# A change to a kernel

A Trainium2 kernel in Tile. Each change is traced through the code before it is run; then its result is given, and at the end why.

## The inputs

From the reference program:

~~~python
D_MODEL = 1024
BATCH = 1
SEQ = 512
DEPTH = 1
D_PLE = 256
M_HEADS = 4
M_QK = 128
M_V = 256
M_WIDTH = M_HEADS * M_V
M_CHUNK = 64
CONV_W = 4
A_HEADS = 8
A_DH = 64
A_WIDTH = A_HEADS * A_DH
IDX_HEADS = 8
IDX_DH = 64
TOPK_MAX = 256
Q_BLOCK = 128
REL_BUCKETS = 32
REL_MAX_DIST = 128
D_MIX = M_WIDTH + A_WIDTH
EPS = 1e-6
PROJ_SIZES = [
    M_HEADS * M_QK,
    M_HEADS * M_QK,
    M_WIDTH,
    M_WIDTH,
    M_WIDTH,
    2 * M_HEADS,
    A_WIDTH,
    A_WIDTH,
    A_WIDTH,
    A_WIDTH,
    IDX_HEADS * IDX_DH,
    IDX_DH,
    IDX_HEADS,
]
PROJ_TOTAL = int(sum(PROJ_SIZES))
SPLIT_POINTS = [int(v) for v in np.cumsum(PROJ_SIZES)[:-1]]
SSD_EXPAND = 2
D_INNER = SSD_EXPAND * D_MODEL
SSD_HEAD_DIM = 64
SSD_HEADS = D_INNER // SSD_HEAD_DIM
SSD_GROUPS = 4
SSD_HEADS_PER_GROUP = SSD_HEADS // SSD_GROUPS
SSD_STATE = 128
SSD_CONV = 4
SSD_CHUNK = 128
SSD_CONV_DIM = D_INNER + 2 * SSD_GROUPS * SSD_STATE
MLA_HEADS = 16
MLA_Q_LORA = 256
MLA_KV_LORA = 128
def setup_inputs(seed=0):
    out = dict(first_inputs(seed))
    for name, value in second_inputs(seed + 1).items():
        if name != "x":
            out[name + "_2"] = value
    return out
def setup_inputs(seed=0):
    import zlib
    import numpy as np
    out = dict(_drawn_inputs(seed))
    spreads = {}
    factors = {'norm_mix_g_2': 3.398,
     'conv_ssd_b_2': 10.887,
     'ssd_norm_g_2': 19.447,
     'q_a_norm_g_2': 8.0,
     'kv_a_norm_g_2': 8.0,
     'q_norm_g_2': 8.0,
     'k_norm_g_2': 8.0,
     'gate_b_2': 8.0,
     'norm_ffn_g_2': 11.264,
     'conv_ffn_b_2': 12.658,
     'd_skip_2': 61.916}
    for name, (base, spread) in spreads.items():
        noise = np.random.default_rng([zlib.crc32(name.encode()), seed]).standard_normal(out[name].shape)
        drawn = base * np.exp(spread * noise) if base else spread * noise
        out[name] = __import__('jax').numpy.asarray(drawn.astype(out[name].dtype))
    for name, factor in factors.items():
        out[name] = (out[name] * factor).astype(out[name].dtype)
    return out
~~~

## The kernel

This version passes the check below. Parts that the changes do not touch are left out, as marked.

~~~python
import math
from contextlib import ExitStack
import numpy as np
import concourse.bass as bass
import concourse.tile as tile
from concourse import mybir
F32 = mybir.dt.float32
F32R = mybir.dt.float32r
I32 = mybir.dt.int32
AF = mybir.ActivationFunctionType
OP = mybir.AluOpType
AX = mybir.AxisListType
PSUM = bass.MemoryType.PSUM
DRAM = bass.MemoryType.DRAM
S = 512
D = 1024
NB = 4
EPS = 1e-6
NEG = -1.0e30
class Net:
    def __init__(self, ctx, tc, A, out, tap=None):
        self.ctx, self.tc, self.nc, self.A, self.out = ctx, tc, tc.nc, A, out
        self.tap = tap or (lambda name, aps: None)
        self.cp = ctx.enter_context(tc.tile_pool(name="const", bufs=1))
        self.wp = ctx.enter_context(tc.tile_pool(name="w", bufs=3))
        self.xp = ctx.enter_context(tc.tile_pool(name="x", bufs=1))
        self.sp = None
        self.pp = ctx.enter_context(tc.tile_pool(name="p", bufs=1, space=PSUM))
        self.dp = ctx.enter_context(tc.tile_pool(name="d", bufs=1, space=DRAM))
        self.n = 0
        self.bufs = {"xa": 16, "xo": 16}
        self.pools = {"xa": self.xp, "xo": self.xp}
        self.stack = []
    def nm(self, base):
        self.n += 1
        return f"{base}{self.n}"
    def slot(self, tag, dt=F32, cols=512):
        return self.pools[tag].tile([128, cols], dt, name=self.nm(tag), tag=tag, bufs=self.bufs[tag])
    def phase(self, name, bufs):
        g = self.tc.tile_pool(name=name, bufs=1, reuse_waits="tile")
        p = g.__enter__()
        if not self.stack:
            self.sp = p
        self.ip = p
        self.stack.append(g)
        self.bufs.update(bufs)
        for t in bufs:
            self.pools[t] = p
    def end_phase(self):
        self.stack.pop().__exit__(None, None, None)
        self.ip = self.sp
    def small(self, shape, dt=F32, bufs=4, tag=None):
        tag = tag or ("sm" + "x".join(map(str, shape)))
        return self.sp.tile(shape, dt, name=self.nm("sm"), tag=tag, bufs=bufs)
    def bank(self, tag):
        return self.pp.tile([128, 512], F32, name=self.nm("ps"), tag=tag,
                            bufs=4)
    def const(self, shape, dt, name):
        return self.cp.tile(shape, dt, name=name)
    def pc(self, shape, dt, name):
        return self.ip.tile(shape, dt, name=name, tag=name, bufs=1)
    def act(self, out, in_, func=AF.Copy, bias=0.0, scale=1.0, accum=None):
        if func == AF.Copy and not (isinstance(scale, float) and isinstance(bias, float)):
            func = AF.Identity
        self.nc.scalar.activation(out, in_, func, bias=bias, scale=scale, accum_out=accum)
    def stt(self, out, in0, scalar, in1, op0=OP.mult, op1=OP.add, **k):
        self.nc.vector.scalar_tensor_tensor(out, in0, scalar, in1, op0=op0, op1=op1, **k)
    def mm3(self, out, a, b, start, stop):
        ah, al = a
        bh, bl = b
        mm = self.nc.tensor.matmul
        mm(out, ah, bh, start=start, stop=False, skip_group_check=True)
        mm(out, ah, bl, start=False, stop=False, skip_group_check=True)
        mm(out, al, bh, start=False, stop=stop, skip_group_check=True)
    def mm(self, out, a, b, start=True, stop=True):
        self.nc.tensor.matmul(out, a, b, start=start, stop=stop, skip_group_check=True)
    def tr(self, out, in_):
        k = in_.shape[0]
        self.nc.tensor.transpose(out, in_, self.ident[:k, :k])
    def split(self, hi, lo, src, scale=None):
        if scale is None:
            self.act(hi, src)
            self.nc.vector.tensor_tensor(lo, src, hi.bitcast(F32), op=OP.subtract)
        else:
            self.act(hi, src, scale=scale)
            self.stt(lo, src, scale, hi.bitcast(F32), OP.mult, OP.subtract)
    def pair(self, tag):
        return self.slot(tag, F32R), self.slot(tag, F32R)
    def weights(self, parts, k0, nk):
# ... lines 90 to 94 left out
        for w, c0, n in parts:
            ld = w.shape[-1]
            src = bass.AP(tensor=w.tensor, offset=w.offset + k0 * 128 * ld + c0,
# ... lines 98 to 106 left out
    def gemm_tok(self, X, parts, evac, k0=0):
        n = sum(p[2] for p in parts)
        kt = len(X)
        ps = [self.bank("g") for _ in range(NB)]
        gr = self.granules(kt)
        for gi, (k, nk) in enumerate(gr):
            h, l = self.weights(parts, k0 + k, nk)
            for m in range(NB):
                for j in range(nk):
                    xh, xl = X[k + j]
                    c = slice(m * 128, m * 128 + 128)
                    self.mm3(ps[m][:, :n], (xh[:, c], xl[:, c]), (h[:, j, :], l[:, j, :]),
                             gi == 0 and j == 0, gi == len(gr) - 1 and j == nk - 1)
        for m in range(NB):
            evac(m, ps[m][:, :n])
    def gemm_feat(self, X, parts, evac, k0=0):
        n = sum(p[2] for p in parts)
        cols = [(c, min(128, n - c)) for c in range(0, n, 128)]
        kt = len(X)
        ps = [self.bank("g") for _ in cols]
        gr = self.granules(kt)
        for gi, (k, nk) in enumerate(gr):
            h, l = self.weights(parts, k0 + k, nk)
            for i, (c, w) in enumerate(cols):
                for j in range(nk):
                    self.mm3(ps[i][:w, :], (h[:, j, c:c + w], l[:, j, c:c + w]), X[k + j],
                             gi == 0 and j == 0, gi == len(gr) - 1 and j == nk - 1)
        for i, (c, w) in enumerate(cols):
            evac(i, ps[i][:w, :])
# ... lines 136 to 142 left out
        self.ident = self.const([128, 128], F32, "ident")
        v.tensor_scalar(self.ident, jp, 0.0, None, op0=OP.is_equal)
# ... lines 145 to 148 left out
        self.ones = self.const([128, 128], F32, "ones")
# ... lines 150 to 176 left out
    def row_bcast(self, dst, ap, n, off=0):
        self.nc.scalar.dma_start(dst, bass.AP(tensor=ap.tensor, offset=ap.offset + off,
                                              ap=[[0, 128], [1, n]]))
    def rstd(self, sums, n):
        k, g, v = sums.shape[1], self.nc.gpsimd, self.nc.vector
        if k < 4:
            g.tensor_scalar(sums, sums, 1.0 / n, EPS, op0=OP.mult, op1=OP.add)
            g.tensor_tensor(sums, sums, self.mhalf.to_broadcast([128, k]), op=OP.pow)
            return
        w = self.small([128, 2, k])
        h, t = w[:, 0], w[:, 1]
        v.tensor_scalar(sums, sums, 1.0 / n, EPS, op0=OP.mult, op1=OP.add)
        v.tensor_scalar(h, sums, 0.5, None, op0=OP.mult)
        v.tensor_scalar(t.bitcast(I32), sums.bitcast(I32), 1, None, op0=OP.logical_shift_right)
        v.tensor_scalar(sums.bitcast(I32), t.bitcast(I32), -1.0, float(0xdf3759df - 2 ** 32),
                        op0=OP.mult, op1=OP.add)
        for _ in range(3):
            v.tensor_tensor(t, sums, sums, op=OP.mult)
            v.tensor_tensor(t, t, h, op=OP.mult)
            self.stt(sums, t, 1.5, sums, OP.subtract, OP.mult)
    def square_sum(self, acc, src):
        junk = self.sp.tile([128, 512], F32, name=self.nm("junk"), tag="junk", bufs=1)
        n = 1
        for d in src.shape[1:]:
            n *= d
        self.act(junk[:, :n], src, AF.Square, accum=acc)
# ... lines 203 to 206 left out
    def to_feat1(self, src, dst, scale=None):
        ps = self.bank("t")
        for m in range(NB):
            self.tr(ps[:, m * 128:m * 128 + 128], src(m))
        self.split(dst[0], dst[1], ps, scale)
    def softplus(self, out, x, shape):
# ... lines 213 to 226 left out
        self.stt(out, p, 2.0, e, OP.mult, OP.add)
    def conv_feat(self, ps, dst, taps, bias=None):
        n = len(taps)
        self.act(dst, ps, AF.Identity, bias=0.0 if bias is None else bias, scale=taps[-1])
        for j in range(1, n):
            self.stt(dst[:, j:], ps[:, :S - j], taps[n - 1 - j], dst[:, j:], OP.mult, OP.add)
    def block1(self):
        nc, A, v = self.nc, self.A, self.nc.vector
        x, w_in = A["x"], A["w_in"]
        self.phase("b1", {"x": 24, "a": 5, "v": 12, "vf": 2})
# ... lines 237 to 242 left out
        self.cols = self.columns([
            ("norm_in", A["norm_in"], 8), ("conv_w", A["conv_w"], 32), ("m_norm", A["m_norm"], 8),
            ("norm_mix", A["norm_mix_g_2"], 8), ("norm_ffn", A["norm_ffn_g_2"], 8),
            ("ssd_b", A["conv_ssd_b_2"], 24), ("ssd_g", A["ssd_norm_g_2"], 16),
            ("qa_g", A["q_a_norm_g_2"], 2), ("kva_g", A["kv_a_norm_g_2"], 1),
            ("ssd_w", A["conv_ssd_w_2"], 96)])
        C = self.cols
        bg = self.const([128, 8], F32, "bg")
        self.row_bcast(bg, A["b_gate"], 8)
        sq = self.small([128, NB, 2])
        st = self.small([128, NB])
        for m in range(NB):
            for hf in range(2):
                self.square_sum(sq[:, m, hf:hf + 1], rows[m][hf])
            v.tensor_tensor(st[:, m:m + 1], sq[:, m, 0:1], sq[:, m, 1:2], op=OP.add)
            self.rstd(st[:, m:m + 1], D)
            for hf in range(2):
                v.tensor_scalar(rows[m][hf], rows[m][hf], st[:, m:m + 1], None, op0=OP.mult)
        U = [self.pair("xa") for _ in range(8)]
        self.to_feat(rows, C["norm_in"], U)
        ik = self.pair("x")
        gt = self.const([128, NB, 16], F32, "gt")
        def ev_c0(i, ps):
            s0 = self.slot("a")
            self.act(s0[:80], ps)
            for b in (0, 64):
                self.act(ik[0][b:b + 64], ps[:64])
                v.tensor_tensor(ik[1][b:b + 64], ps[:64], ik[0][:64].bitcast(F32), op=OP.subtract)
            pt = self.bank("t")
            for m in range(NB):
                self.tr(pt[:, m * 80:m * 80 + 80], s0[:80, m * 128:m * 128 + 128])
            v.tensor_copy(gt, pt[:, :320].rearrange("p (m c) -> p m c", m=NB)[:, :, 64:80])
        self.gemm_feat(U, [(w_in, 6664, 72), (w_in, 4096, 8)], ev_c0)
# ... lines 276 to 278 left out
        iq = [self.pair("x") for _ in range(4)]
        self.gemm_feat(U, [(w_in, 6152, 512)], lambda i, ps: self.split(iq[i][0], iq[i][1], ps))
# ... lines 281 to 294 left out
        self.gemm_feat(U, [(w_in, 5640, 512)], ev_z)
        self.out_block1(Xo, outs, az)
        self.end_phase()
    def indexer(self, j, iq, ik, iw):
        nc, v = self.nc, self.nc.vector
        W = 128 * (j + 1)
        acc = self.sp.tile([128, W], F32, name=self.nm("mask"), tag=f"mask{j}", bufs=1)
        t = slice(j * 128, j * 128 + 128)
        for h in range(8):
            b = slice((h % 2) * 64, (h % 2) * 64 + 64)
            ps = self.bank("t")
            q = iq[h // 2]
            self.mm3(ps[:, :W], (q[0][b, t], q[1][b, t]), (ik[0][b, :W], ik[1][b, :W]), True, True)
            r = self.slot("a")
            self.act(r[:, :W], ps[:, :W], AF.Relu)
            if h == 0:
                v.tensor_scalar(acc, r[:, :W], iw[:, j, 0:1], None, op0=OP.mult)
            else:
                self.stt(acc, r[:, :W], iw[:, j, h:h + 1], acc)
        nc.gpsimd.affine_select(acc[:, t], acc[:, t], pattern=[[-1, 128]], compare_op=OP.is_ge,
                                fill=-3.0e38, base=0, channel_multiplier=1)
        return acc
    def select(self, acc):
        v = self.nc.vector
        m8 = self.small([128, 8])
        for _ in range(16):
            v.max(m8, acc)
# ... lines 322 to 328 stand in the diff
        nc.scalar.dma_start(oh[:32, :384], A["onehot"])
        rb = self.const([32, 8], F32, "rb")
        nc.scalar.dma_start(rb, A["rel_bias"])
        ps = self.bank("t")
        self.mm(ps[:8, :384], rb, oh[:32, :384])
        g = self.slot("a")
        v.tensor_copy(g[:8, :384], ps[:8, :384])
        gd = self.dp.tile([8, 384], F32, name="gd")
        nc.scalar.dma_start(gd, g[:8, :384])
        self.toep = []
        for h in range(0, 8, 2):
            tf = self.slot("a")
            nc.scalar.dma_start(tf.rearrange("p (a b) -> p a b", a=2),
                                bass.AP(tensor=gd.tensor, offset=gd.offset + h * 384,
                                        ap=[[1, 128], [384, 2], [1, 256]]))
            ps = self.bank("t")
            self.mm(ps, self.flip, tf)
            T = self.slot("x").rearrange("p (a b) -> p a b", a=2)
            v.tensor_copy(T, ps.rearrange("p (a b) -> p a b", a=2))
            nc.gpsimd.affine_select(T[:, :, 128:], T[:, :, 128:], pattern=[[0, 2], [-1, 128]],
                                    compare_op=OP.is_ge, fill=NEG, base=0, channel_multiplier=1)
            self.toep.append(T)
        far = self.const([128, 8], F32, "far")
        nc.scalar.dma_start(far, bass.AP(tensor=A["rel_bias"].tensor, offset=A["rel_bias"].offset + 31 * 8,
                                         ap=[[0, 128], [1, 8]]))
        self.far = far
    def pipeline(self, tasks):
        prev = None
        for first, second in tasks:
            got = first()
            if prev is not None:
                prev[0](prev[1])
            prev = (second, got)
        prev[0](prev[1])
    OFF = (0, 128, 384, 768)
    TOFF = (0, 512, 896, 1152)
    def probs(self, logits):
        nc, v = self.nc, self.nc.vector
        P = self.big("P")
        mx, sm = self.small([128, NB]), self.small([128, NB])
        for j in range(NB):
            o, W = self.OFF[j], 128 * (j + 1)
            logits(j, P[:, o:o + W], mx[:, j:j + 1])
        v.tensor_scalar(mx, mx, -1.0, None, op0=OP.mult)
        for j in range(NB):
            o, W = self.OFF[j], 128 * (j + 1)
            self.act(P[:, o:o + W], P[:, o:o + W], AF.Exp, bias=mx[:, j:j + 1], accum=sm[:, j:j + 1])
        v.reciprocal(sm, sm)
        for j in range(NB):
            o, W = self.OFF[j], 128 * (j + 1)
            nc.gpsimd.tensor_scalar(P[:, o:o + W], P[:, o:o + W], sm[:, j:j + 1], 0.0,
                                    op0=OP.mult, op1=OP.add)
        return P
    def pv(self, P, out, vt, col, first, last):
        H, L = self.big("ph", F32R), self.big("pl", F32R)
        for i in range(NB):
            ps = self.bank("t")
            for j in range(i, NB):
                o = self.OFF[j] + i * 128
                self.tr(ps[:, j * 128:j * 128 + 128], P[:, o:o + 128])
            c = slice(i * 128, 512)
            o = self.TOFF[i]
            if i < NB - 1:
                hi, lo = H[:, o:o + 512 - i * 128], L[:, o:o + 512 - i * 128]
                self.split(hi, lo, ps[:, c])
                vh, vl = vt[i]
                self.mm3(out[:, c], (vh[:, col:col + 128], vl[:, col:col + 128]), (hi, lo),
                         first and i == 0, False)
            else:
                f = self.sp.tile([128, 128], F32, name=self.nm("ptf"), tag="ptf", bufs=2)
                self.act(f, ps[:, c])
                self.mm(out[:, c], vt[i][:, col:col + 128], f, False, last)
    def vtiles(self, tags):
        res = []
        for i in range(NB):
# ... lines 404 to 406 left out
            res.append(ts if i < NB - 1 else ts[0])
        return res
    def vsplit(self, vt, m, src):
        view = lambda t: t.rearrange("p (b c) -> p b c", b=3)[:, 0::2, :]
        if m < NB - 1:
            h, l = view(vt[m][0]), view(vt[m][1])
            self.act(h, src)
            self.nc.vector.tensor_tensor(l, src, h.bitcast(F32), op=OP.subtract)
        else:
            self.act(view(vt[m]), src)
    def dsa_unit(self, hf, U):
        nc, v, A = self.nc, self.nc.vector, self.A
        w_in = A["w_in"]
        qk = [self.pair("x") for _ in range(4)]
        c = hf * 256
        self.gemm_feat(U, [(w_in, 4104 + c, 256), (w_in, 4616 + c, 256)],
                       lambda i, ps: self.split(qk[i][0], qk[i][1], ps, 0.125 if i < 2 else None))
# ... lines 424 to 457 left out
        self.pipeline([(lambda pr=pr, e=e: first(hf * 4 + pr * 2 + e, qk[pr], qk[2 + pr], slice(e * 64, e * 64 + 64)),
                        lambda P, pr=pr, e=e: second(P, pr, e)) for pr in range(2) for e in range(2)])
        return res
    def mgates(self, gt, bg):
# ... lines 462 to 477 left out
        one, F, M = self.slot("a"), self.slot("a"), self.slot("a")
# ... lines 479 to 491 left out
        ps = self.bank("t")
# ... lines 493 to 499 left out
    def mlstm_unit(self, hf, U, Xo):
        nc, v, A, C = self.nc, self.nc.vector, self.A, self.cols
# ... lines 502 to 513 left out
        def ev_v(m, ps):
            hi, lo = (t.rearrange("p (h c) -> p h c", h=2) for t in mv[m])
            src = ps.rearrange("p (h c) -> p h c", h=2)
# ... lines 517 to 522 left out
        def first(e):
# ... lines 524 to 527 left out
            E = self.big("P")
# ... lines 529 to 543 left out
        def second(E, e):
            h = hf * 2 + e
            H, L = self.big("ph", F32R), self.big("pl", F32R)
# ... lines 547 to 571 left out
        self.gemm_tok(U, [(w_in, 2048 + hf * 512, 512)], ev_o)
# ... lines 573 to 576 left out
        self.gemm_tok(U, [(w_in, 3072 + hf * 512, 512)], ev_z)
        for kk in range(4):
            kt = hf * 4 + kk
            Xo[kt] = self.pair("xo")
            self.to_feat1(lambda m: hn[m][:, kk * 128:kk * 128 + 128], Xo[kt], C["m_norm"][:, kt:kt + 1])
    def out_block1(self, Xo, outs, az):
        nc, v, A, C = self.nc, self.nc.vector, self.A, self.cols
        w_out = A["w_out"]
        h = [[None, None] for _ in range(NB)]
        for c in range(2):
# ... lines 587 to 589 left out
            self.gemm_tok(Xo[:8], [(w_out, c * 512, 512)],
                          lambda m, ps: v.tensor_tensor(h[m][c], ps, h[m][c], op=OP.add))
        pr = []
        for m in range(NB):
            t = self.slot("a")
            nc.scalar.dma_start(t[:, :256], A["p"][0, 0, m * 128:m * 128 + 128, :])
            pr.append(t)
        Pt = [self.pair("xo") for _ in range(2)]
        for k in range(2):
            self.to_feat1(lambda m: pr[m][:, k * 128:k * 128 + 128], Pt[k])
        pw = [[None, None] for _ in range(NB)]
        for c in range(2):
# ... lines 602 to 604 left out
            self.gemm_tok(Pt, [(A["w_ple"], c * 512, 512)], ev_p)
        for t in range(4):
            Xo[8 + t] = self.pair("xo")
# ... lines 608 to 610 left out
            v.tensor_tensor(lo, outs[t], hi.bitcast(F32), op=OP.subtract)
        self.tap("Xo2", [a for p in Xo[8:] for a in p])
        Ht = [None] * 8
        for c in range(2):
            self.gemm_tok(Xo[8:], [(w_out, c * 512, 512)],
                          lambda m, ps: v.tensor_tensor(h[m][c], ps, h[m][c], op=OP.add), k0=8)
            for k in range(4 * c, 4 * c + 4):
                Ht[k] = self.pair("xa")
                self.to_feat1(lambda m: h[m][c][:, (k % 4) * 128:(k % 4) * 128 + 128], Ht[k])
        nf = [self.slot("x") for _ in range(2)]
        for c in range(2):
            self.row_bcast(nf[c], A["norm_final"], 512, c * 512)
        sq, st = self.small([128, NB, 2]), self.small([128, NB])
        for c in range(2):
            def ev_g(m, ps):
# ... lines 626 to 628 left out
                v.tensor_tensor(h[m][c], h[m][c], s, op=OP.add)
                self.square_sum(sq[:, m, c:c + 1], h[m][c])
            self.gemm_tok(Ht, [(A["w_ple_gate"], c * 512, 512)], ev_g)
        self.x1 = self.dp.tile([S, D], F32, name="x1")
        s2, st2 = self.small([128, NB, 2]), self.small([128, NB])
        for m in range(NB):
            b = slice(m, m + 1)
            v.tensor_tensor(st[:, b], sq[:, m, 0:1], sq[:, m, 1:2], op=OP.add)
            self.rstd(st[:, b], D)
            for c in range(2):
                self.stt(h[m][c], h[m][c], st[:, b], nf[c], OP.mult, OP.mult)
                self.square_sum(s2[:, m, c:c + 1], h[m][c])
                nc.sync.dma_start(self.x1[m * 128:m * 128 + 128, c * 512:c * 512 + 512], h[m][c])
            v.tensor_tensor(st2[:, b], s2[:, m, 0:1], s2[:, m, 1:2], op=OP.add)
            self.rstd(st2[:, b], D)
        self.tap("x1", [h[m][c] for m in range(NB) for c in range(2)])
        for m in range(NB):
            for c in range(2):
                v.tensor_scalar(h[m][c], h[m][c], st2[:, m:m + 1], None, op0=OP.mult)
        self.U2 = [self.pair("xo") for _ in range(8)]
        self.to_feat(h, C["norm_mix"], self.U2)
        self.tap("U2", [a for p in self.U2 for a in p])
    def block2(self):
        nc, A, v = self.nc, self.A, self.nc.vector
        w2 = A["w_in_2"]
        self.phase("b2", {"a": 5})
        self.ssd_consts()
        U2 = self.U2
        cf = A["conv_ffn_w_2"]
        self.cols.update(self.columns([("ffn_w%d" % t, cf[0, t], 44) for t in range(3)]
                                      + [("ffn_b", A["conv_ffn_b_2"], 44)]))
        self.phase("mla", {"T": 8, "tok": 2, "v": 16, "vf": 3})
        a0 = []
        def ev_a0(m, ps):
            t = self.slot("T")
# ... lines 664 to 686 stand in the diff
        sq = self.small([128, 3, NB])
        for m in range(NB):
            self.square_sum(sq[:, 0, m:m + 1], a0[m][:, 32:288])
            self.square_sum(sq[:, 1, m:m + 1], a0[m][:, 288:416])
            self.square_sum(sq[:, 2, m:m + 1], a0[m][:, 416:448])
        self.rstd(sq[:, 0, :], 256)
        self.rstd(sq[:, 1, :], 128)
        for m in range(NB):
            v.tensor_scalar(a0[m][:, 32:288], a0[m][:, 32:288], sq[:, 0, m:m + 1], None, op0=OP.mult)
            v.tensor_scalar(a0[m][:, 288:416], a0[m][:, 288:416], sq[:, 1, m:m + 1], None, op0=OP.mult)
        lat = [self.pair("xa") for _ in range(3)]
        for k in range(2):
            self.to_feat1(lambda m: a0[m][:, 32 + k * 128:160 + k * 128], lat[k], C["qa_g"][:, k:k + 1])
        self.to_feat1(lambda m: a0[m][:, 288:416], lat[2], C["kva_g"])
        gq, gk = self.pc([128, 96], F32, "gq"), self.pc([128, 96], F32, "gk")
        self.row_bcast(gq, A["q_norm_g_2"], 96)
        self.row_bcast(gk, A["k_norm_g_2"], 96)
        v.tensor_scalar(gq, gq, 96.0 ** -0.5, None, op0=OP.mult)
        rt = self.pc([128, NB, 32], F32, "rt")
        nc.scalar.dma_start(rt, A["rope"].rearrange("(m p) c -> p m c", p=128))
        causal = self.pc([128, 512], F32, "causal")
        v.memset(causal, 0.0)
        nc.gpsimd.affine_select(causal[:, 384:], causal[:, 384:], pattern=[[-1, 128]], compare_op=OP.is_ge,
                                fill=NEG, base=0, channel_multiplier=1)
        def rope(r, nh):
            co, si = (rt[:, :, None, o:o + 16].to_broadcast([128, NB, nh, 16]) for o in (0, 16))
            x1, x2 = r[:, :, :, 0:16], r[:, :, :, 16:32]
            t = self.ip.tile([128, 768], F32, name=self.nm("rtmp"), tag="rtmp", bufs=1)
# ... lines 715 to 720 left out
            g.tensor_tensor(x1, a, b, op=OP.subtract)
            g.tensor_tensor(a, x2, co, op=OP.mult)
            g.tensor_tensor(x2, c, a, op=OP.add)
        kr = self.pc([128, NB, 32], F32, "kr")
# ... lines 725 to 727 left out
        X = [None] * 8
        self.gates = self.dp.tile([S, D], F32, name="gates")
        st = {0: self.mla_batch(0, lat, gq, gk, kr, sq[:, 2, :], rope)}
        def gates(c):
            gb = self.slot("a")
            self.row_bcast(gb[:, :256], A["gate_b_2"], 256, 1024 + c * 256)
            def ev(m, ps):
                t = self.slot("a")[:, :256]
                v.tensor_tensor(t, ps, gb[:, :256], op=OP.add)
                self.act(t, t, AF.Sigmoid)
                nc.sync.dma_start(self.gates[m * 128:m * 128 + 128, c * 256:c * 256 + 256], t)
            self.gemm_tok(U2, [(w2, 6592 + c * 256, 256)], ev)
        def first(h):
            b = h // 4
            tok, vt = st[b]
            got = self.mla_logits(tok, h % 4, causal), vt[h // 2 % 2]
            return got
        def second(got, h):
            P, vt = got
            if h % 2 == 0:
                st["out"] = self.bank("t")
            self.pv(P, st["out"], vt, h % 2 * 64, h % 2 == 0, h % 2 == 1)
            if h % 2 == 1:
                X[h // 2] = self.pair("xa")
                self.split(X[h // 2][0], X[h // 2][1], st["out"])
            b = h // 4
            if h % 4 == 1 and b < 3:
                st[b + 1] = self.mla_batch(b + 1, lat, gq, gk, kr, sq[:, 2, :], rope)
            if h % 2 == 0:
                if h < 14:
                    self.fill_z(U2, h // 2 + 1)
# ... lines 759 to 761 left out
        self.tap("Xm", [a for p in X for a in p])
        self.ymla = self.dp.tile([S, D], F32, name="ymla")
        for c in range(2):
            G = []
            for m in range(NB):
                G.append(self.slot("T"))
# ... lines 768 to 771 left out
            self.gemm_tok(X, [(A["w_mla_proj_2"], c * 512, 512)], ev_y)
    def mla_batch(self, b, lat, gq, gk, kr, sqr, rope):
        nc, A, v = self.nc, self.A, self.nc.vector
# ... lines 775 to 778 left out
        sq = self.small([128, 2, NB, 4])
        def scale(i):
            v.tensor_tensor(t5[:, :, i], t5[:, :, i], sq[:, i, :, :, None].to_broadcast([128, NB, 4, 96]),
                            op=OP.mult)
        def junk():
            return self.sp.tile([128, 512], F32, name=self.nm("junk"), tag="junk", bufs=1)
        def ev_q(m, ps):
            p = ps.rearrange("p (h c) -> p h c", h=4)
            jk = junk()
            self.act(jk[:, :384], ps, AF.Square)
            v.tensor_reduce(sq[:, 0, m], heads(jk[:, :384]), axis=AX.X, op=OP.add)
            v.tensor_tensor(qt[m], p, gq[:, None, :].to_broadcast([128, 4, 96]), op=OP.mult)
        self.gemm_tok(lat[:2], [(A["w_uq_2"], b * 384, 384)], ev_q)
        rope(t5[:, :, 0, :, 64:96], 4)
        self.rstd(sq[:, 0].rearrange("p m h -> p (m h)"), 96)
        scale(0)
        vt = [self.vtiles(("v", "vf")) for _ in range(2)]
        def ev_kv(m, ps):
# ... lines 797 to 799 left out
            self.act(j3, p[:, :, :64], AF.Square)
            v.tensor_reduce(sq[:, 1, m], j3, axis=AX.X, op=OP.add)
            v.tensor_tensor(sq[:, 1, m], sq[:, 1, m], sqr[:, m:m + 1].to_broadcast([128, 4]), op=OP.add)
            k = kt[m]
            v.tensor_tensor(k[:, :, :64], p[:, :, :64], gk[:, None, :64].to_broadcast([128, 4, 64]), op=OP.mult)
            nc.gpsimd.tensor_copy(k[:, :, 64:], kr[:, m:m + 1, :].to_broadcast([128, 4, 32]))
            for pr in range(2):
                self.vsplit(vt[pr], m, p[:, pr * 2:pr * 2 + 2, 64:])
        self.gemm_tok(lat[2:], [(A["w_ukv_2"], b * 512, 512)], ev_kv)
        self.rstd(sq[:, 1].rearrange("p m h -> p (m h)"), 96)
        scale(1)
        return tok, vt
    def mla_logits(self, tok, h, causal):
        tT = []
        for o in (0, 384):
            ps = self.bank("t")
            for m in range(NB):
                self.tr(ps[:96, m * 128:m * 128 + 128], tok[:, m * 768 + o + h * 96:m * 768 + o + h * 96 + 96])
            p2 = self.pair("T")
            self.split(p2[0][:96], p2[1][:96], ps[:96])
            tT.append(p2)
        q, k = tT
        def logits(j, dst, mx):
            W = 128 * (j + 1)
            N = max(W, 256)
            t = slice(j * 128, j * 128 + 128)
            ps = self.bank("t")
            self.mm3(ps[:, :N], (q[0][:96, t], q[1][:96, t]), (k[0][:96, :N], k[1][:96, :N]), True, True)
            self.nc.vector.tensor_tensor_reduce(dst, ps[:, :W], causal[:, 512 - W:], op0=OP.add, op1=OP.max,
# ... lines 829 to 846 stand in the diff
        for m in range(NB):
            s = slice(m * 32, m * 32 + 32)
            self.stt(a[:, s], dt[:, s], -1.0, al, OP.mult, OP.mult)
        for w, t in ((self.upper, ac), (self.ones, at)):
            ps = self.bank("t")
            self.mm(ps[:, :128], w, a)
            v.tensor_copy(t, ps[:, :128])
        v.tensor_tensor(dte, at, ac, op=OP.subtract)
# ... lines 855 to 860 stand in the diff
        self.act(acr[:32], ps[:32])
# ... lines 862 to 879 stand in the diff
            self.conv_feat(ps, t, [C["ssd_w"][:, k * 24 + ct:k * 24 + ct + 1] for k in range(4)],
# ... lines 881 to 905 stand in the diff
        self.row_bcast(gb, self.A["gate_b_2"], 512, c * 512)
        def ev(m, ps):
            t = self.slot("x")
            self.nc.vector.tensor_tensor(t, ps, gb, op=OP.add)
            self.act(t, t, AF.Sigmoid)
            res.append(t)
        self.gemm_tok(U2, [(self.A["w_in_2"], 5568 + c * 512, 512)], ev)
# ... lines 913 to 1031 stand in the diff
        v = self.nc.vector
        for c in range(2):
            def ev(m, ps):
                if g == 0:
                    self.acc[m][c] = self.slot("x")
                    self.act(self.acc[m][c], ps)
                else:
                    v.tensor_tensor(self.acc[m][c], ps, self.acc[m][c], op=OP.add)
            self.gemm_tok(X, [(self.A["w_ssd_proj_2"], c * 512, 512)], ev, k0=4 * g)
    def out_mix(self, gate):
        nc, A, v, C = self.nc, self.A, self.nc.vector, self.cols
        w2 = A["w_in_2"]
        acc = self.acc
        Yt = [None] * 8
        for c in range(2):
            for m in range(NB):
                r = slice(m * 128, m * 128 + 128)
                ym = self.slot("x")
                nc.sync.dma_start(ym, self.ymla[r, c * 512:c * 512 + 512])
                nc.gpsimd.tensor_tensor(acc[m][c], acc[m][c], gate[c][m], op=OP.mult)
                v.tensor_tensor(acc[m][c], acc[m][c], ym, op=OP.add)
            for k in range(4 * c, 4 * c + 4):
                Yt[k] = self.pair("xa")
                self.to_feat1(lambda m: acc[m][c][:, (k % 4) * 128:(k % 4) * 128 + 128], Yt[k])
        self.x2 = self.dp.tile([S, D], F32, name="x2")
        h = [[None, None] for _ in range(NB)]
        sq, st = self.small([128, NB, 2]), self.small([128, NB])
        for c in range(2):
# ... lines 1060 to 1062 left out
            def ev_o(m, ps):
                v.tensor_tensor(h[m][c], ps, h[m][c], op=OP.add)
                self.square_sum(sq[:, m, c:c + 1], h[m][c])
                nc.sync.dma_start(self.x2[m * 128:m * 128 + 128, c * 512:c * 512 + 512], h[m][c])
            self.gemm_tok(Yt, [(A["w_o_2"], c * 512, 512)], ev_o)
        for m in range(NB):
            b = slice(m, m + 1)
            v.tensor_tensor(st[:, b], sq[:, m, 0:1], sq[:, m, 1:2], op=OP.add)
            self.rstd(st[:, b], D)
            for c in range(2):
                v.tensor_scalar(h[m][c], h[m][c], st[:, b], None, op0=OP.mult)
        self.U3 = [self.pair("xo") for _ in range(8)]
        self.to_feat(h, C["norm_ffn"], self.U3)
        self.tap("U3", [a for p in self.U3 for a in p])
    def ffn(self):
        nc, A, v, C = self.nc, self.A, self.nc.vector, self.cols
        self.phase("b3", {"x": 12, "a": 14})
# ... lines 1080 to 1085 left out
        for k0, n in ((0, 8), (8, 8), (16, 6)):
            X = []
            for k in range(k0, k0 + n, 2):
                gate = [None, None]
                def ev(i, ps):
                    ct = k + i % 2 + (22 if i >= 2 else 0)
                    t = self.slot("a")
                    self.conv_feat(ps, t, [C["ffn_w%d" % j][:, ct:ct + 1] for j in range(3)],
                                   C["ffn_b"][:, ct:ct + 1])
                    if i < 2:
                        self.act(t, t, AF.Silu)
                        gate[i] = t
                    else:
                        v.tensor_tensor(t, gate[i - 2], t, op=OP.mult)
                        X.append(self.pair("xa"))
                        self.act(X[-1][0], t)
                        v.tensor_tensor(X[-1][1], t, X[-1][0].bitcast(F32), op=OP.subtract)
                self.gemm_feat(self.U3, [(up, k * 128, 256), (up, 2816 + k * 128, 256)], ev)
            for c in range(2):
                def ev_d(m, ps):
                    v.tensor_tensor(acc[m][c], ps, acc[m][c], op=OP.add)
                    if k0 == 16:
                        nc.sync.dma_start(self.out[0, m * 128:m * 128 + 128, c * 512:c * 512 + 512], acc[m][c])
                self.gemm_tok(X, [(down, c * 512, 512)], ev_d, k0=k0)
        self.end_phase()
NAMES = ["x", "p", "w_in", "b_gate", "conv_w", "w_out", "norm_in", "m_norm", "rel_bias", "w_ple",
         "w_ple_gate", "norm_final", "norm_mix_g_2", "w_in_2", "conv_ssd_w_2", "conv_ssd_b_2",
         "dt_bias_2", "a_log_2", "d_skip_2", "ssd_norm_g_2", "w_ssd_proj_2", "q_a_norm_g_2", "w_uq_2",
         "kv_a_norm_g_2", "w_ukv_2", "q_norm_g_2", "k_norm_g_2", "w_mla_proj_2", "gate_b_2", "w_o_2",
         "norm_ffn_g_2", "w_up_2", "conv_ffn_w_2", "conv_ffn_b_2", "w_down_2"]
def shape_constants():
# ... lines 1117 to 1123 left out
    ang = np.arange(S, dtype=np.float32)[:, None] * inv[None, :].astype(np.float32)
    rope = np.concatenate([np.cos(ang), np.sin(ang)], axis=1).astype(np.float32)
    return {"onehot": onehot, "rope": rope}
def net(tc, A, out, tap=None, stop=None):
# ... lines 1128 to 1133 left out
def kernel(**inputs):
# ... lines 1135 to 1137 left out
    arrays, A = {}, {}
    data = {n: np.ascontiguousarray(inputs[n]) for n in NAMES}
    data.update(shape_constants())
    for name, a in data.items():
        arrays[f"in_{name}_dram"] = a
        A[name] = nc.dram_tensor(f"in_{name}_dram", a.shape, mybir.dt.from_np(a.dtype), kind="ExternalInput").ap()
# ... lines 1144 to 1148 left out
~~~

## The check

Each version is built for the chip and then run in the instruction-level simulator with its race detector on. The run must end, and the outputs must be finite and agree with the reference within bounds. A version can fail by a data race, a semaphore race, a deadlock, NaN or inf, wrong values, a read of memory that it has not written, or a refusal by the build. The simulator fills memory that was never written with NaN and refuses most reads of bytes that still belong to an earlier tile. Tile gives a tile its slot at its first write; tiles of one tag take their slots in the order in which the code first writes them, while other ready work may be reordered; a deadlock over slots is found when the kernel is built. The race detector takes semaphore waits and drains, with what follows from them, as order. Queue order serves between TensorE's matmuls and transposes, except in the row-tile case below; on another engine it does not order a compute instruction's write after an earlier compute instruction's read, whatever the distance. It also counts as data races, when nothing orders them, two engines on one PSUM bank and 32-partition quadrant, reads included; two matmuls from different row tiles of one tiling mode into one bank and quadrant; and two Pool instructions in which different Q7 cores both read or both write the same 16 partitions, the cores being counted from each operand's start partition. A wait on an engine's compute instruction covers its earlier compute instructions. Most reads of SBUF or PSUM bytes last written under another tensor's name are refused, padding included.

## Change 1, to the kernel above

~~~diff
--- before.py
+++ after.py
@@ -322,7 +322,7 @@
             v.match_replace(acc, m8, acc, -3.4e38)
         v.tensor_scalar(acc, acc, -3.2e38, NEG, op0=OP.is_gt, op1=OP.mult)
     def big(self, tag, dt=F32):
-        return self.sp.tile([128, 1280], dt, name=self.nm(tag), tag=tag, bufs={"P": 2, "ph": 1, "pl": 1}[tag])
+        return self.ip.tile([128, 1280], dt, name=self.nm(tag), tag=tag, bufs={"P": 2, "ph": 1, "pl": 1}[tag])
     def toeplitz(self):
         nc, v, A = self.nc, self.nc.vector, self.A
         oh = self.slot("a")
@@ -664,23 +664,22 @@
             self.act(t[:, :448], ps)
             a0.append(t)
         self.gemm_tok(U2, [(w2, 5120, 448)], ev_a0)
-        self.zd = self.dp.tile([2048, S], F32, name="zd")
+        self.zd = self.dp.tile([S, 2048], F32, name="zd")
         self.fill_z(U2, 0)
         self.ssd_prep(a0)
         self.mla(a0, U2)
         self.end_phase()
-        self.phase("ssd", {"x": 28})
+        self.phase("ssd", {"x": 32, "e": 5, "s": 4})
         self.out_mix(self.ssd(U2))
         self.end_phase()
         self.end_phase()
         self.ffn()
     def fill_z(self, U2, i):
-        def ev(j, ps):
-            t = self.slot("a")
+        def ev(m, ps):
+            t = self.slot("a")[:, :256]
             self.act(t, ps, AF.Silu)
-            r = i * 256 + j * 128
-            self.nc.sync.dma_start(self.zd[r:r + 128, :], t)
-        self.gemm_feat(U2, [(self.A["w_in_2"], i * 256, 256)], ev)
+            self.nc.sync.dma_start(self.zd[m * 128:m * 128 + 128, i * 256:i * 256 + 256], t)
+        self.gemm_tok(U2, [(self.A["w_in_2"], i * 256, 256)], ev)
     def mla(self, a0, U2):
         nc, A, v, C = self.nc, self.A, self.nc.vector, self.cols
         w2 = A["w_in_2"]
@@ -829,18 +828,19 @@
                                                 scale=1.0, scalar=-3.0e38, accum_out=mx)
         return self.probs(logits)
     def ssd_consts(self):
-        dt, dte, eac, cd, ac = (self.pc([128, 128], F32, n) for n in ("dt", "dte", "eac", "cd", "ac"))
-        self.sd = (dt, dte, eac, cd, ac, self.pc([64, 512], F32R, "acr"), self.pc([64, 32], F32R, "sel"),
-                   self.pc([128, 16], F32, "dsk"))
+        dt, dte, eac, cd, nac = (self.pc([128, 128], F32, n) for n in ("dt", "dte", "eac", "cd", "nac"))
+        self.sd = (dt, dte, eac, cd, nac, self.pc([64, 512], F32R, "acr"), self.pc([64, 32], F32R, "sel"),
+                   self.pc([128, 32], F32, "dsk"))
     def ssd_prep(self, a0):
         nc, A, v = self.nc, self.A, self.nc.vector
         dtb, al = self.pc([128, 32], F32, "dtb"), self.pc([128, 32], F32, "al")
         self.row_bcast(dtb, A["dt_bias_2"], 32)
         self.row_bcast(al, A["a_log_2"], 32)
         self.act(al, al, AF.Exp)
-        dt, dte, eac, cd, ac, acr, sel, dsk = self.sd
+        dt, dte, eac, cd, nac, acr, sel, dsk = self.sd
+        self.row_bcast(dsk, A["d_skip_2"], 32)
         tmp = self.slot("a")
-        dtr, a, at = (tmp[:, k * 128:k * 128 + 128] for k in range(3))
+        dtr, a, at, ac = (tmp[:, k * 128:k * 128 + 128] for k in range(4))
         for m in range(NB):
             v.tensor_tensor(dtr[:, m * 32:m * 32 + 32], a0[m][:, :32], dtb, op=OP.add)
         self.softplus(dt, dtr, [128, 128])
@@ -855,6 +855,7 @@
         self.act(dte, dte, AF.Exp)
         self.act(eac, ac, AF.Exp)
         self.act(cd, at, AF.Exp)
+        v.tensor_scalar(nac, ac, -1.0, None, op0=OP.mult)
         ps = self.bank("t")
         for m in range(NB):
             self.tr(ps[:32, m * 128:m * 128 + 128], ac[:, m * 32:m * 32 + 32])
@@ -862,18 +863,9 @@
         v.tensor_tensor(acr[32:64], ps[:32], acr[:32].bitcast(F32), op=OP.subtract)
         v.tensor_copy(sel[:32], self.ident[:32, :32])
         v.tensor_copy(sel[32:64], self.ident[:32, :32])
-        hot = self.pc([2, 128], F32, "hot")
-        v.tensor_copy(hot.rearrange("p (a b) -> p a b", a=2), self.ident[:2, 0:2, None].to_broadcast([2, 2, 64]))
-        dk = self.pc([2, 16], F32, "dk")
-        d = A["d_skip_2"]
-        nc.scalar.dma_start(dk, bass.AP(tensor=d.tensor, offset=d.offset, ap=[[1, 2], [2, 16]]))
-        ps = self.bank("t")
-        self.mm(ps[:, :16], hot, dk)
-        v.tensor_copy(dsk, ps[:, :16])
     def ssd(self, U2):
-        A = self.A
-        w2, wp = A["w_in_2"], A["w_ssd_proj_2"]
-        C = self.cols
+        A, C = self.A, self.cols
+        w2 = A["w_in_2"]
         self.acc = [[None, None] for _ in range(NB)]
         def conv_silu(ps, ct):
             t = self.slot("x")
@@ -881,25 +873,25 @@
                            C["ssd_b"][:, ct:ct + 1])
             self.act(t, t, AF.Silu)
             return t
-        prev, gate = None, []
-        for g in range(4):
+        def inputs(g):
             bc, xs = [], []
             self.gemm_feat(U2, [(w2, 4096 + g * 128, 128), (w2, 4608 + g * 128, 128)],
                            lambda i, ps: bc.append(conv_silu(ps, 16 + 4 * i + g)))
             self.gemm_feat(U2, [(w2, 2048 + g * 512, 512)],
                            lambda i, ps: xs.append(conv_silu(ps, g * 4 + i)))
-            y = self.ssd_core(g, bc, xs)
-            if prev is not None:
-                self.ssd_proj(g - 1, prev)
-            z = []
-            for i in range(4):
-                z.append(self.slot("x"))
-                r = g * 512 + i * 128
-                self.nc.sync.dma_start(z[i], self.zd[r:r + 128, :])
-            prev = self.ssd_finish(g, y, z)
+            return bc, xs
+        gate, X = [], None
+        got = inputs(0)
+        for g in range(4):
+            y = self.ssd_core(g, *got)
+            if g < 3:
+                got = inputs(g + 1)
+            if g > 0:
+                self.ssd_proj(g - 1, X)
+            X = self.ssd_finish(g, y)
             if g > 1:
                 gate.append(self.ssd_gate(U2, g - 2))
-        self.ssd_proj(3, prev)
+        self.ssd_proj(3, X)
         return gate
     def ssd_gate(self, U2, c):
         gb, res = self.slot("a"), []
@@ -913,119 +905,105 @@
         return res
     def ssd_core(self, g, bc, xs):
         nc, v = self.nc, self.nc.vector
-        dt, dte, eac, cd, ac, acr, sel, dsk = self.sd
+        dt, dte, eac, cd, nac, acr, sel, dsk = self.sd
         BF, CF = bc
         hd = lambda t: t.rearrange("p (h c) -> p h c", h=8)
         col = lambda t, c: t[:, c * 32 + g * 8:c * 32 + g * 8 + 8, None].to_broadcast([128, 8, 64])
         cs = lambda c: slice(c * 128, c * 128 + 128)
         Cp, Bt = self.pair("x"), self.pair("x")
-        P1, P2 = self.big("P"), self.big("P")
-        YO, GS = (None, P1[:, :512], P1[:, 512:1024], P2[:, :512]), P2[:, 512:1024]
         self.act(Cp[0], CF)
-        v.tensor_tensor(Cp[1], CF, Cp[0].bitcast(F32), op=OP.subtract)
+        nc.gpsimd.tensor_tensor(Cp[1], CF, Cp[0].bitcast(F32), op=OP.subtract)
+        ps = self.bank("t")
+        for c in range(3):
+            self.tr(ps[:, cs(c)], BF[:, cs(c)])
+        self.split(Bt[0][:, :384], Bt[1][:, :384], ps[:, :384])
+        GS = self.slot("x")
         ps = self.bank("t")
         for c in range(NB):
             self.mm(ps[:, cs(c)], BF[:, cs(c)], CF[:, cs(c)])
         self.act(GS, ps)
         nc.gpsimd.affine_select(GS, GS, pattern=[[0, NB], [1, 128]], compare_op=OP.is_ge, fill=0.0,
                                 base=0, channel_multiplier=-1)
-        ps = self.bank("t")
-        for c in range(3):
-            self.tr(ps[:, cs(c)], BF[:, cs(c)])
-        self.split(Bt[0][:, :384], Bt[1][:, :384], ps[:, :384])
-        xdt = []
+        xdt, Y = [], []
         for c in range(NB):
             ps = self.bank("t")
             for i in range(4):
                 self.tr(ps[:, cs(i)], xs[i][:, cs(c)])
-            t = self.slot("x")
+            t, y = self.slot("x"), self.slot("x")
+            self.act(y, ps)
             v.tensor_tensor(hd(t), hd(ps), col(dt, c), op=OP.mult)
+            nc.gpsimd.tensor_tensor(hd(y), hd(y), dsk[:, g * 8:g * 8 + 8, None].to_broadcast([128, 8, 64]),
+                                    op=OP.mult)
             xdt.append(t)
+            Y.append(y)
         st = self.slot("x")
+        def halves(src):
+            p = self.pair("s")
+            self.act(p[0], src)
+            nc.gpsimd.tensor_tensor(p[1], src, p[0].bitcast(F32), op=OP.subtract)
+            return p
         def state(c):
-            xd, H, L = self.slot("a"), self.big("ph", F32R), self.big("pl", F32R)
-            xp, sp = (H[:, :512], L[:, :512]), (H[:, 512:1024], L[:, 512:1024])
+            xd = self.slot("a")
             nc.gpsimd.tensor_tensor(hd(xd), hd(xdt[c]), col(dte, c), op=OP.mult)
-            self.act(xp[0], xd)
-            v.tensor_tensor(xp[1], xd, xp[0].bitcast(F32), op=OP.subtract)
             ps = self.bank("t")
-            self.mm3(ps, (Bt[0][:, cs(c)], Bt[1][:, cs(c)]), xp, True, True)
+            self.mm3(ps, (Bt[0][:, cs(c)], Bt[1][:, cs(c)]), halves(xd), True, True)
             if c == 0:
                 v.tensor_copy(st, ps)
             else:
                 nc.gpsimd.tensor_tensor(hd(st), hd(st), col(cd, c), op=OP.mult)
                 v.tensor_tensor(st, ps, st, op=OP.add)
-            self.act(sp[0], st)
-            v.tensor_tensor(sp[1], st, sp[0].bitcast(F32), op=OP.subtract)
-            return sp
+            return halves(st)
         def carried(c, sp):
-            ps = self.bank("t")
+            ps, t = self.bank("t"), self.slot("a")
             self.mm3(ps, (Cp[0][:, cs(c + 1)], Cp[1][:, cs(c + 1)]), sp, True, True)
-            v.tensor_tensor(hd(YO[c + 1]), hd(ps), col(eac, c + 1), op=OP.mult)
-        def decay(pr):
-            M = []
-            for e in range(2):
-                h = g * 8 + pr * 2 + e
+            v.tensor_tensor(hd(t), hd(ps), col(eac, c + 1), op=OP.mult)
+            nc.gpsimd.tensor_tensor(Y[c + 1], Y[c + 1], t, op=OP.add)
+        def decay(h):
+            ps, E = self.bank("t"), self.slot("e")
+            self.mm(ps, sel[:, g * 8 + h:g * 8 + h + 1].to_broadcast([64, 128]), acr)
+            for c in range(NB):
+                b = c * 32 + g * 8 + h
+                self.act(E[:, cs(c)], ps[:, cs(c)], AF.Exp, bias=nac[:, b:b + 1])
+            self.stt(E, E, 1.0, GS, OP.min, OP.mult)
+            return E
+        def output(q, E):
+            for c0 in (0, 2):
                 ps = self.bank("t")
-                self.mm(ps, sel[:, h:h + 1].to_broadcast([64, 128]), acr)
-                E = self.slot("a")
-                for c in range(NB):
-                    v.tensor_scalar(E[:, cs(c)], ps[:, cs(c)], ac[:, c * 32 + h:c * 32 + h + 1], 0.0,
-                                    op0=OP.subtract, op1=OP.min)
-                self.act(E, E, AF.Exp)
-                nc.gpsimd.tensor_tensor(E, E, GS, op=OP.mult)
-                M.append(E)
-            return M
-        def output(pr, M):
-            out = self.bank("t")
-            for e in range(2):
-                for c in range(NB):
-                    x = xdt[c][:, (pr * 2 + e) * 64:(pr * 2 + e) * 64 + 64]
-                    self.mm(out[e * 64:e * 64 + 64, cs(c)], x, M[e][:, cs(c)], c == 0, c == 0)
-            for c in range(1, NB):
-                self.mm(out[:, cs(c)], YO[c][:, cs(pr)], self.ident, False, True)
-            self.stt(xs[pr], xs[pr], dsk[:, g * 4 + pr:g * 4 + pr + 1], out)
+                for c in (c0, c0 + 1):
+                    for e in range(4):
+                        o, x = (c - c0) * 256 + e * 64, (q * 4 + e) * 64
+                        self.mm(ps[:, o:o + 64], E[e][:, cs(c)], xdt[c][:, x:x + 64])
+                for c in (c0, c0 + 1):
+                    y, o = Y[c][:, q * 256:q * 256 + 256], (c - c0) * 256
+                    v.tensor_tensor(y, ps[:, o:o + 256], y, op=OP.add)
         s0 = state(0)
-        M0 = decay(0)
+        E0 = [decay(0), decay(1)]
         carried(0, s0)
         s1 = state(1)
-        M1 = decay(1)
+        E0 += [decay(2), decay(3)]
         carried(1, s1)
         s2 = state(2)
+        E1 = [decay(4)]
         carried(2, s2)
-        output(0, M0)
-        M2 = decay(2)
-        output(1, M1)
-        M3 = decay(3)
-        output(2, M2)
-        output(3, M3)
-        return xs
-    def ssd_finish(self, g, y, z):
+        output(0, E0)
+        E1 += [decay(h) for h in (5, 6, 7)]
+        output(1, E1)
+        return Y
+    def ssd_finish(self, g, Y):
         nc, v, C = self.nc, self.nc.vector, self.cols
-        ss = self.slot("x")
-        for i in range(4):
-            v.tensor_tensor(y[i], y[i], z[i], op=OP.mult)
-            if i == 0:
-                self.act(ss, y[0], AF.Square)
-            else:
-                t = self.slot("a")
-                self.act(t, y[i], AF.Square)
-                nc.gpsimd.tensor_tensor(ss, ss, t, op=OP.add)
-        ps = self.bank("t")
-        for m in range(NB):
-            self.mm(ps[:, m:m + 1], ss[:, m * 128:m * 128 + 128], self.ones[:, :1])
-        r = self.small([128, NB])
-        v.tensor_copy(r, ps[:, :NB])
-        self.rstd(r, 512)
-        ps = self.bank("t")
-        for m in range(NB):
-            self.mm(ps[:, m * 128:m * 128 + 128], r[:, m:m + 1].to_broadcast([128, 128]), self.ident)
-        self.act(ss, ps)
+        sq = self.small([128, NB])
+        for m in range(NB):
+            z = self.slot("a")
+            nc.sync.dma_start(z, self.zd[m * 128:m * 128 + 128, g * 512:g * 512 + 512])
+            nc.gpsimd.tensor_tensor(Y[m], Y[m], z, op=OP.mult)
+            self.square_sum(sq[:, m:m + 1], Y[m])
+        self.rstd(sq, 512)
+        for m in range(NB):
+            v.tensor_scalar(Y[m], Y[m], sq[:, m:m + 1], None, op0=OP.mult)
         X = []
         for i in range(4):
-            nc.gpsimd.tensor_tensor(y[i], y[i], ss, op=OP.mult)
             X.append(self.pair("xa"))
-            self.split(X[i][0], X[i][1], y[i], C["ssd_g"][:, g * 4 + i:g * 4 + i + 1])
+            self.to_feat1(lambda m: Y[m][:, i * 128:i * 128 + 128], X[i], C["ssd_g"][:, g * 4 + i:g * 4 + i + 1])
         self.tap(f"Xs{g}", [a for p in X for a in p])
         return X
     def ssd_proj(self, g, X):
~~~

### Trace

1. The diff, hunk by hunk.
   - `big` allocates from `self.ip` instead of `self.sp` (tags P, ph, pl).
   - `zd` becomes [512, 2048]; `fill_z` uses `gemm_tok`.
   - The ssd phase has tags x 32, e 5, s 4.
   - `ac` becomes a quarter of `tmp`; `nac = -ac` is kept instead. `dsk` is [128, 32], filled by `row_bcast`; `hot`/`dk` go.
   - `ssd` issues `inputs(g + 1)` before projection and finish.
   - `ssd_core` is token-major: Y in "x", decay in "e", halves in "s", `Exp` before `min`, outputs in 64-column blocks of a "t" bank.
   - `ssd_finish` normalises per token and transposes with `to_feat1`.

2. `big`: is `ip` always an open pool? In block 1 `phase("b1")` sets both `self.sp = p` and `self.ip = p`. In block 2 `probs` and `pv` run inside `mla`, so `ip` is the mla pool. The new ssd code has no `big` call, so no request reaches a closed pool.

3. Space. P takes 2 x 5120 bytes, ph and pl 5120 each: 20 KiB leaves b2 and enters mla, so mla's sum does not move. The ssd pool goes from 56 KiB to 64 + 10 + 8 = 82 KiB, and the base under it lost 20 KiB, a net 6 KiB. The full base cannot be added up because allocations are left out. For comparison, mla on the same base holds T 16 KiB, two tok tiles of 4 x 768 x 4 = 12 KiB each, P/ph/pl 20 KiB and sixteen v tiles whose three 128-byte-multiple blocks are read through columns up to 192 or more. T, tok and big are already 60 KiB; v at 192 columns would add 12 KiB, causal 2 KiB, rtmp 3 KiB and vf and rt more. That is near 82 KiB, so a refusal is not excluded by a sum but looks unlikely.

4. `zd`. `fill_z(U2, i)` evacuates `ps` of [128, 256] into `self.slot("a")[:, :256]` and writes rows m*128, columns i*256. Calls are i = 0, then `h // 2 + 1` for even h below 14: 1 to 7. All 2048 columns are covered. `ssd_finish` reads 512 columns at g*512, filled by i = 2g and 2g+1. The DRAM tile is tracked, so the load waits for both stores.

5. `ssd_prep`. `tmp` has 512 columns and `for k in range(4)` ends at 512. `for w, t in ((self.upper, ac), (self.ones, at))` writes `ac` before `eac`, `nac` and the transposes read it. `nac` and `dsk` come from `ssd_consts`, while `ip` is b2, so both outlive mla. `row_bcast(dsk, ..., 32)` writes all 32 head columns; reads take g*8 to g*8+8, at most 32.

6. Slots of "x". Inputs take 2 + 4 = 6; a core takes Cp 2, Bt 2, GS 1, xdt and Y 8, st 1: 14.
   - g = 0: 6 + 14 = 20, then inputs(1) brings 26 even with nothing freed.
   - g = 1: core 1 needs 20; Y of group 0 ended in finish(0), earlier in the code. Inputs(2) comes after core 1, when only Y needs to survive: 4 + 6, and acc in proj(0) adds 8, making 18.
   - g = 2: after finish, gate(0) adds 4.
   - g = 3: 6 + 14 + 8 + 4 = 32, exactly the pool. No further inputs; gate(1) comes after Y is consumed by `to_feat1`.
   
   The peak of 32 depends only on releases by instructions earlier in the code, so no cycle forms.

7. Slots of "e" and "s". Decays 0 to 3 hold 4, decay(4) the fifth, then `output(0, E0)` frees four before decays 5 to 7. In "s", state(0) takes two for `halves(xd)` and two for `halves(st)`; the `xd` pair frees after `mm3`, and `carried(0, s0)` frees the other. At state(1), xd takes the freed pair and st's pair waits on carried(0), already written. All four slots turn over in code order. "a" has one of xd, t, gb or z briefly; five serve. "xa": X(g) is four pairs, 8 of 16, and `ssd_proj(g - 1, X)` precedes the next finish.

8. New engine placements. `nc.gpsimd.tensor_tensor(Cp[1], CF, ...)`, `halves`, Y scaling and `Y[c + 1]` additions all have SBUF operands; the PSUM values pass first through `self.act(y, ps)` or VectorE. Pool operands all start at partition 0 with 128 rows, so each Q7 core keeps its own partitions between neighbouring Pool instructions. Cross-engine order on Y (ACT, Pool, VectorE) is generated by Tile from the tile accesses.

9. Decay arithmetic. `ps[s, t] = ac_t` from `sel` and `acr`, bias `nac[s]`: exp(ac_t - ac_s), with s on partitions. Column `c * 32 + g * 8 + h` matches `sel` column g*8+h. `self.stt(E, E, 1.0, GS, OP.min, OP.mult)` multiplies by GS, zero for t < s.
   Question: what of t < s, where ac_t - ac_s is positive? The old code took `op1=OP.min` with 0.0 before `Exp`; the new one clamps after. At s = 127, t = 0 the argument is the sum of 127 values of dt*exp(a_log). It exceeds 88.7 when the mean is above 0.7; the drawing of these inputs is left out, but `norm_mix_g_2` is scaled by 3.398, so it is plausible. Then E holds +inf. `min(inf, 1)` is 1 and 1 * 0 is 0, so nothing non-finite leaves the `stt`. The stated condition asks that outputs be finite; whether an inf inside a scratch tile is itself refused stays open.

10. Output blocks. `self.mm(ps[:, o:o + 64], E[e][:, cs(c)], xdt[c][:, x:x + 64])` gives [t, 64], with o = (c - c0)*256 + e*64: 0 to 448, the whole 512-column bank. Each has start True. Does a later start destroy earlier blocks? The Trainium skill's PSUM page says `first_mm` clears bits over the bank and not data; no block accumulates later, so the sums stand. The VectorE add follows all eight matmuls, and Tile orders accesses to one bank. For q = 1, x reaches 448 and `y` columns 256 to 512: heads 4 to 7, matching E1.

11. State path. `Bt` is written in 384 columns and read for c = 0 to 2. `carried(c)` uses Cp block c+1 and eac of c+1 and adds into `Y[c + 1]`, already written in the xdt loop. Y[0] correctly gets no carried part.

12. Finish. `square_sum` writes each `sq` column with ACT's accumulator; four columns complete before `rstd(sq, 512)`, whose k = 4 takes the VectorE branch. The mean covers the group's 512 features per token. `to_feat1` returns features i*128 with `ssd_g` column g*4+i, as the projection's `k0=4 * g` expects.

13. Weighing. Indexing, slots, PSUM use and engine legality close. The riskiest new access is the unclamped `Exp` into E; `OP.min` with 1.0, then GS's zeros, closes it for the outputs. The remaining doubts are a simulator refusal of that transient inf and, much smaller, space. A pass is the forecast.

Verdict before the run: it passes the check (chance of passing: 69 in 100).

### Result

The version produced NaN or inf.

~~~text
NonfiniteError: dt.float32@ps1872_9698_set:[[512, 128], [1, 128]]_acted has 210 nonfinite elements, 1.28173828125%
~~~

## Trying a fix

Step 9 found this. The layout `[[512, 128], [1, 128]]` is one 128 x 128 block of bank `ps1872`, which `decay` passes to `Exp`: 210 of 16384 elements, 1.28173828125%, are nonfinite. The simulator refuses that activation's result before `OP.min` runs; clamping must precede `Exp`.

~~~diff
--- before.py
+++ after.py
@@ -964,6 +964,7 @@
             for c in range(NB):
                 b = c * 32 + g * 8 + h
-                self.act(E[:, cs(c)], ps[:, cs(c)], AF.Exp, bias=nac[:, b:b + 1])
-            self.stt(E, E, 1.0, GS, OP.min, OP.mult)
+                v.tensor_scalar(E[:, cs(c)], ps[:, cs(c)], nac[:, b:b + 1], 0.0, op0=OP.add, op1=OP.min)
+            self.act(E, E, AF.Exp)
+            nc.gpsimd.tensor_tensor(E, E, GS, op=OP.mult)
             return E
         def output(q, E):
~~~

VectorE adds `nac` and caps the argument at 0.0, so `Exp` gives at most 1 and `GS` still zeroes the columns below the diagonal. No tile, slot or byte is added, and Pool multiplies SBUF operands only, all from partition 0. The pool space and "e" turnover are unchanged, and allocation came before the failing run. What remains is a fault in the token-major output, finish or slot reuse that the early stop hid; none shows in the printed lines. Chance of passing: 88 in 100.

The patched version passed the check.

The passing run confirms that clamping before `Exp` removes the refusal, and the check found no second fault behind it; the patched version was not run on a chip. The patch cures the overflow itself, since the argument no longer exceeds 0.0. It gives up part of the change: `Exp` straight from PSUM with `nac` as bias, and the fused `OP.min` and `OP.mult` on VectorE. Moving the multiplication by `GS` to Pool is not part of the cure; only the clamp before `Exp` is. The printed lines show no second place to mend.

## Why change 1 failed

The stated check lists NaN or inf among the failures, and the message shows that an activation's own result counts, so a later clamp comes too late. The kernel before the change was protected by `op0=OP.subtract, op1=OP.min` with 0.0 ahead of `Exp`.

On a chip (not run) min(inf, 1) is 1 and GS zeroes it, so by the code's arithmetic only the checker objects.

The trace in hindsight. Step 9 found the overflow and then left it undecided: "The stated condition asks that outputs be finite; whether an inf inside a scratch tile is itself refused stays open." The check lists NaN or inf among the failures without limiting them to outputs. Step 13 kept the refusal only as a remaining doubt and forecast a pass because `OP.min` with 1.0 rescues the outputs, and step 9 treated the magnitude as merely plausible. The draws of `a_log_2` and `dt_bias_2` are not printed, so the size could not be computed; but the removed lines clamped the difference at 0.0 before `Exp`, a sign that the argument needed a bound. The arithmetic of step 9, 127 terms with a mean above 0.7, holds. The patched version keeps the indexing, slots and PSUM blocks that steps 4 to 7 and 10 closed, and passes with them. Step 3's space estimate was never a full sum, though the patched version, which adds no tile, fits.

To carry over. When a change moves a clamp from before an `Exp` to after it, check the sign and size of the argument in the masked half, and count an inf there as a failure wherever the check watches intermediate values.
